# Rescheduling around the first MLP matrix product: scratch tile for the weight-pair sums, norm insertion points, early product order, and pacing of the adaLN columns in the conv layer

A Trainium2 kernel in Tile, reviewed for correctness before it was run.

## The reference

~~~python
import jax, jax.numpy as jnp
from jax import lax
import numpy as np
D_MODEL = 1024
BATCH = 1
SEQ = 1024
DEPTH = 2
N_MIXERS = 2
CONV_WIDTH = 31
HGRN_HEADS = 8
HGRN_DK = D_MODEL // HGRN_HEADS
HGRN_DV = D_MODEL // HGRN_HEADS
FORGET_DIM = HGRN_HEADS * HGRN_DK
CHUNK = 64
D_FF = 4 * D_MODEL
N_CONV_LAYERS = (DEPTH + 1) // 2
N_HGRN_LAYERS = DEPTH // 2
EPS = 1e-6
kernel_name = "hybrid_conformer_hgrn2_adaln_encoder"
def rms_norm(x, g):
    xf = x.astype(jnp.float32)
    y = xf * lax.rsqrt(jnp.mean(xf * xf, axis=-1, keepdims=True) + EPS)
    return (y * g.astype(jnp.float32)).astype(x.dtype)
def layer_norm(x, g, b):
    xf = x.astype(jnp.float32)
    mu = jnp.mean(xf, axis=-1, keepdims=True)
    xc = xf - mu
    y = xc * lax.rsqrt(jnp.mean(xc * xc, axis=-1, keepdims=True) + EPS)
    return (y * g.astype(jnp.float32) + b.astype(jnp.float32)).astype(x.dtype)
def modulate(h, shift, scale):
    return h * (1 + scale[:, None, :]) + shift[:, None, :]
def hgrn_lower_bounds(lb_logits):
    p = jax.nn.softmax(lb_logits.astype(jnp.float32), axis=0)
    return jnp.cumsum(p, axis=0) - p[0:1]
def conformer_conv(h, w_in, dw_w, dw_b, ln_g, ln_b, w_out):
    a, gate = jnp.split(h @ w_in, 2, axis=-1)
    u = a * jax.nn.sigmoid(gate)
    pad = CONV_WIDTH // 2
    y = lax.conv_general_dilated(
        u, dw_w[:, None, :], window_strides=(1,), padding=[(pad, pad)],
        dimension_numbers=("NWC", "WIO", "NWC"), feature_group_count=D_MODEL)
    y = y + dw_b
    y = jax.nn.silu(layer_norm(y, ln_g, ln_b))
    return y @ w_out
def _chunk_scan(q, logf, k, v):
    _, b_sz, g_sz, c_len, dk = q.shape
    dv = v.shape[-1]
    causal = jnp.tril(jnp.ones((c_len, c_len), dtype=bool))
    def step(state, xs):
        qc, lfc, kc, vc = xs
        bcum = jnp.cumsum(lfc, axis=2)
        o_inter = jnp.einsum("bgtk,bgkv->bgtv", qc * jnp.exp(bcum), state)
        diff = bcum[:, :, :, None, :] - bcum[:, :, None, :, :]
        decay = jnp.exp(jnp.where(causal[:, :, None], diff, -jnp.inf))
        scores = jnp.einsum("bgtk,bgtsk,bgsk->bgts", qc, decay, kc)
        o = o_inter + jnp.einsum("bgts,bgsv->bgtv", scores, vc)
        b_last = bcum[:, :, -1:, :]
        new_state = jnp.exp(b_last[:, :, 0, :])[..., None] * state + jnp.einsum(
            "bgsk,bgsv->bgkv", kc * jnp.exp(b_last - bcum), vc)
        return new_state, o
    state0 = jnp.zeros((b_sz, g_sz, dk, dv), jnp.float32)
    _, out = lax.scan(step, state0, (q, logf, k, v))
    return out
def hgrn2_mixer(h, w_in, lb, gn_g, w_out):
    b_sz, s_len, _ = h.shape
    n_c = s_len // CHUNK
    q, z_f, z_b, v, g = jnp.split(h @ w_in, 5, axis=-1)
    q = jax.nn.silu(q.astype(jnp.float32))
    def dirs(t_fwd, t_bwd):
        t = jnp.stack([t_fwd, t_bwd[:, ::-1]], axis=2).astype(jnp.float32)
        t = t.reshape(b_sz, n_c, CHUNK, 2 * HGRN_HEADS, -1)
        return jnp.transpose(t, (1, 0, 3, 2, 4))
    q2 = dirs(q, q)
    v2 = dirs(v, v)
    z2 = dirs(z_f, z_b)
    lb_h = jnp.tile(lb.astype(jnp.float32).reshape(HGRN_HEADS, HGRN_DK), (2, 1))[None, None, :, None, :]
    logf = jnp.logaddexp(jnp.log(lb_h), jnp.log1p(-lb_h) + jax.nn.log_sigmoid(z2))
    k2 = (1 - lb_h) * jax.nn.sigmoid(-z2)
    out = _chunk_scan(q2, logf, k2, v2)
    out = jnp.transpose(out, (1, 0, 3, 2, 4)).reshape(b_sz, s_len, 2, HGRN_HEADS, HGRN_DV)
    o = out[:, :, 0] + out[:, ::-1, 1]
    o = o * lax.rsqrt(jnp.mean(o * o, axis=-1, keepdims=True) + EPS)
    o = o * gn_g.astype(jnp.float32).reshape(HGRN_HEADS, HGRN_DV)
    o = o.reshape(b_sz, s_len, D_MODEL).astype(h.dtype) * jax.nn.silu(g)
    return o @ w_out
def sq_relu_mlp(h, w1, w2):
    a = jax.nn.relu(h @ w1)
    return (a * a) @ w2
def setup_inputs(seed: int = 0) -> dict:
    key = jax.random.key(seed)
    ks = jax.random.split(key, 20)
    f32 = jnp.float32
    D = D_MODEL
    def nrm(k, shape, scale):
        return jax.random.normal(k, shape, f32) * scale
    return {
        "x": nrm(ks[0], (BATCH, SEQ, D), 1.0),
        "c": nrm(ks[1], (BATCH, D), 1.0),
        "norm1_g": 1.0 + nrm(ks[2], (DEPTH, D), 0.05),
        "norm2_g": 1.0 + nrm(ks[3], (DEPTH, D), 0.05),
        "ada_w": nrm(ks[4], (DEPTH, D, 6 * D), 0.5 * D ** -0.5),
        "ada_b": nrm(ks[5], (DEPTH, 6 * D), 0.01),
        "mlp_w1": nrm(ks[6], (DEPTH, D, D_FF), D ** -0.5),
        "mlp_w2": nrm(ks[7], (DEPTH, D_FF, D), D_FF ** -0.5),
        "conv_w_in": nrm(ks[8], (N_CONV_LAYERS, D, 2 * D), D ** -0.5),
        "conv_dw_w": nrm(ks[9], (N_CONV_LAYERS, CONV_WIDTH, D), CONV_WIDTH ** -0.5),
        "conv_dw_b": nrm(ks[10], (N_CONV_LAYERS, D), 0.01),
        "conv_ln_g": 1.0 + nrm(ks[11], (N_CONV_LAYERS, D), 0.05),
        "conv_ln_b": nrm(ks[12], (N_CONV_LAYERS, D), 0.01),
        "conv_w_out": nrm(ks[13], (N_CONV_LAYERS, D, D), D ** -0.5),
        "hgrn_w_in": nrm(ks[14], (N_HGRN_LAYERS, D, 5 * D), D ** -0.5),
        "hgrn_lb_logits": nrm(ks[15], (DEPTH, FORGET_DIM), 0.5),
        "hgrn_gn_g": 1.0 + nrm(ks[16], (N_HGRN_LAYERS, D), 0.05),
        "hgrn_w_out": nrm(ks[17], (N_HGRN_LAYERS, D, D), D ** -0.5),
        "final_g": 1.0 + nrm(ks[18], (D,), 0.05),
    }
def reference(x, c, norm1_g, norm2_g, ada_w, ada_b, mlp_w1, mlp_w2, conv_w_in, conv_dw_w, conv_dw_b,
              conv_ln_g, conv_ln_b, conv_w_out, hgrn_w_in, hgrn_lb_logits, hgrn_gn_g, hgrn_w_out, final_g):
    cond = jax.nn.silu(c)
    lb_all = hgrn_lower_bounds(hgrn_lb_logits)
    for i in range(DEPTH):
        mod = (cond @ ada_w[i] + ada_b[i]).astype(x.dtype)
        sh1, sc1, g1, sh2, sc2, g2 = jnp.split(mod, 6, axis=-1)
        h = modulate(rms_norm(x, norm1_g[i]), sh1, sc1)
        j = i // N_MIXERS
        if i % N_MIXERS == 0:
            y = conformer_conv(h, conv_w_in[j], conv_dw_w[j], conv_dw_b[j], conv_ln_g[j], conv_ln_b[j],
                               conv_w_out[j])
        else:
            y = hgrn2_mixer(h, hgrn_w_in[j], lb_all[i], hgrn_gn_g[j], hgrn_w_out[j])
        x = x + g1[:, None, :] * y
        h = modulate(rms_norm(x, norm2_g[i]), sh2, sc2)
        x = x + g2[:, None, :] * sq_relu_mlp(h, mlp_w1[i], mlp_w2[i])
    return rms_norm(x, final_g)
_drawn_inputs = setup_inputs
def setup_inputs(seed=0):
    import zlib
    import numpy as np
    out = dict(_drawn_inputs(seed))
    spreads = {}
    factors = {'norm1_g': 3.638,
     'conv_dw_b': 8.0,
     'conv_ln_g': 4.896,
     'conv_ln_b': 8.0,
     'hgrn_lb_logits': 6.935,
     'hgrn_gn_g': 6.413}
    for name, (base, spread) in spreads.items():
        noise = np.random.default_rng([zlib.crc32(name.encode()), seed]).standard_normal(out[name].shape)
        drawn = base * np.exp(spread * noise) if base else spread * noise
        out[name] = __import__('jax').numpy.asarray(drawn.astype(out[name].dtype))
    for name, factor in factors.items():
        out[name] = (out[name] * factor).astype(out[name].dtype)
    return out
~~~

## The kernel before

This version passed the check below.

Parts that the change does not touch are left out, as marked.

~~~python
import itertools
import concourse.bass as bass
import numpy as np
from concourse import mybir
F32 = mybir.dt.float32
F32R = mybir.dt.float32r
U8 = mybir.dt.uint8
I32 = mybir.dt.int32
AF = mybir.ActivationFunctionType
ALU = mybir.AluOpType
P = 128
D = 1024
T = 1024
NB = D // P
H = 512
NH = 8
FF = 4 * D
KW = 31
PAD = KW // 2
EPS = 1e-6
C = 128
NC = T // C
LEVELS = [1, 2, 4, 8, 16, 32, 64]
GATES = [[], [0], [], [1], [], [2], [], [3], [4, 5, 6, 7]]
QUOTA = [5] + [17] * 7 + [5, 10, 10, 10, 10, 10, 13]
NORM = 3
VSPLIT = 72
AT = [(1, 0, 8), (2, 0, 5), (2, 0, 6)]
DN = 202
DV = 172
NWIN = 3
G = 256
NG = D // G
PASS = [range(0, 5), range(5, 8)]
KEPT = [3, 4]
SHIFTS = [(j, t) for j in range(NWIN) for t in range(-1, 5)
          if any(0 <= P * t + p - DV * j + PAD < DV + KW - 1 for p in range(P))]
CPOOL = (5, 6, 7)
OA = [(0, 4), (2, 0), (2, 1)]
OB = [(0, 1, 3), (1, 2, 0), (1, 2, 1)]
NPAIR = FF // P // 2
KH = NB // 2
ORDER = [1, 2, 5, 6, 3, 7, 4]
CB = 3
READY = 4
EARLY = 2
EORDER = [5, 3, 6, 7, 4]
ORDER2 = [1, 5, 6, 3, 7, 2, 4]
NT = NPAIR // 2
OUTS = {1: [(0, 1)], 5: [(1, 0)], 6: [(0, 0)], 3: [(0, 0)], 7: [(1, 0), (1, 1)], 2: [(0, 1)], 4: [(1, 1)]}
SN = [(2, 1), (2, 2), (2, 4)]
SQ = [(1, 1), (1, 2), (1, 4)]
KEEP = 3
QT = 256
AW = 8
PW = [("co", 3), ("co", 4)]
_VECS = [("c", 8), ("norm1_g", 16), ("norm2_g", 16), ("conv_dw_b", 8), ("conv_ln_g", 8), ("conv_ln_b", 8),
         ("hgrn_lb_logits", 16), ("hgrn_gn_g", 8), ("final_g", 8)]
VOFF = {}
_o = 0
for _n, _c in _VECS:
    VOFF[_n] = _o
    _o += _c
NVEC = _o
class K:
    def __init__(self, tc, ins, out):
        self.tc, self.nc, self.ins, self.out = tc, tc.nc, ins, out
        self.uid = self.ndg = 0
        self.pin = self.pins = False
        self.turn = {"acc": 0, "aux": 0}
        self.pq = self.kept = None
    def nm(self, s):
        self.uid += 1
        return f"{s}_{self.uid}"
    def t512(self, s="t"):
        return self.tp.tile([P, H], F32, tag="t", name=self.nm(s))
    def bank(self, tag):
        self.turn[tag] = (self.turn[tag] + 1) % 4
        pool = self.pq if self.pq is not None and self.turn[tag] == 3 else self.pp
        return pool.tile([P, H], F32, tag=tag, name=self.nm(tag))
# ... lines 81 to 84 left out
    def plan(self):
        i = self.ins
        L = []
# ... lines 88 to 96 left out
        for ps in range(len(PASS)):
            for g in range(NG):
                for k in range(0, NB, 2):
                    L.append((("ci", ps, g, k // 2), [w_in[:, k + i, :, g * G:(g + 1) * G] for i in range(2)], "whole"))
# ... lines 101 to 126 left out
    def raw(self):
        return self.wp.tile([P, 1024], F32, tag="raw", name=self.nm("raw"), bufs=4)
# ... lines 129 to 144 left out
    def prep(self, upto):
        while self.wnext <= min(upto, len(self.wlist) - 1):
# ... lines 147 to 150 left out
            if kind == "pair" and key[2] == 0:
                self.prep_early(key[1])
                continue
            raws = self.raws.pop(key)
            self.wready[key] = {"std": self.prep_std, "spill": self.prep_std, "again": self.prep_again,
                                "whole": self.prep_std,
                                "pair": self.prep_pair}[kind](key, aps, raws, kind)
            self.wnext += 1
    def wtiles(self, key):
        pool, tag = self.extra.get(key, ("wp", "w"))
        bufs = {} if key in self.extra else {"bufs": 6}
        return [getattr(self, pool).tile([P, 1024], F32R, tag=tag, name=self.nm(t), **bufs) for t in ("wh", "wl")]
    def prep_std(self, key, aps, raws, kind):
        nc = self.nc
        raw = raws[0]
        n = aps[0].shape[-1]
        wh, wl = self.wtiles(key)
        nc.scalar.copy(out=wh, in_=raw)
        eng = nc.gpsimd if key in PW else nc.vector
        eng.tensor_tensor(out=wl, in0=raw, in1=wh.bitcast(F32), op=ALU.subtract)
        if kind == "whole":
            return wh, wl
        if kind == "spill":
            self.wdram[key] = [self.dp.tile([P, 1024], F32, tag=t, name=t) for t in (self.nm("wd"), self.nm("wd"))]
            for d, w in zip(self.wdram[key], (wh, wl)):
                nc.sync.dma_start(out=d, in_=w.bitcast(F32))
        return [(wh[:, k * n:(k + 1) * n], wl[:, k * n:(k + 1) * n]) for k in range(1024 // n)]
    def prep_again(self, key, aps, raws, kind):
        w = self.wtiles(key)
        for t, d in zip(w, self.wdram[key[:2]]):
            self.nc.sync.dma_start(out=t.bitcast(F32), in_=d)
        return [tuple(t[:, k * P:(k + 1) * P] for t in w) for k in range(NB)]
    def pair(self, raws):
        nc = self.nc
        r1, r2 = (r.rearrange("p (k n) -> p k n", n=2 * P) for r in raws)
        a11, a21, a12, a22 = (r[:, :, j * P:(j + 1) * P] for r in (r1, r2) for j in range(2))
        s1 = self.t512("s1").rearrange("p (k n) -> p k n", n=P)
        ops = {}
        src = {1: a11, 2: a12, 5: s1, 6: a11, 3: a12, 7: a21, 4: a22}
        sums = [(s1, a21, a22, ALU.add), (a21, a11, a21, ALU.subtract), (a11, s1, a11, ALU.subtract),
                (a12, a12, a11, ALU.subtract)]
        need = {1: 0, 2: 0, 5: 2, 6: 3}
        def run(i):
            while 4 - len(sums) < need.get(i, 4):
                out, a, b, op = sums.pop(0)
                nc.gpsimd.tensor_tensor(out=out, in0=a, in1=b, op=op)
            w = self.wp.tile([P, 2, KH * P], F32R, tag="w", name=self.nm("wp"), bufs=6)
            hi, lo = (w[:, j].rearrange("p (k n) -> p k n", n=P) for j in range(2))
            nc.scalar.copy(out=hi, in_=src[i])
            nc.vector.tensor_tensor(out=lo, in0=src[i], in1=hi.bitcast(F32), op=ALU.subtract)
            ops[i] = w
        return ops, run
    def prep_pair(self, key, aps, raws, kind):
        ops, run = self.pair(raws)
        for i in ORDER:
            run(i)
        return ops
    def prep_early(self, layer):
        self.fetch(self.wnext + EARLY - 1)
        pairs = []
        for p in range(EARLY):
            key = ("w1", layer, p)
            pairs.append(self.pair(self.raws.pop(key)))
            self.wready[key] = pairs[p][0]
        self.wnext += EARLY
        self.early = [(p, i) for p in range(EARLY) for i in ORDER[:2]] + [(p, i) for i in EORDER for p in range(EARLY)]
        self.pairs = pairs
        self.prep_next(2 * EARLY)
    def prep_next(self, n=1):
        for _ in range(n):
            if self.early:
                p, i = self.early.pop(0)
                self.pairs[p][1](i)
                if i == EORDER[-1]:
                    self.pairs[p] = None
    def weights(self, key, ahead=2):
        if ahead:
            self.prep(self.windex[key] + ahead)
# ... lines 229 to 241 left out
    def mm3_paced(self, ps, w, acts, swap=False):
        n = len(acts)
        for k in range(n):
            hi, lo = acts[k] if swap else (acts[k][:, 0], acts[k][:, 1])
            wh, wl = w[k]
            for i, (a, b) in enumerate(((wh, hi), (wh, lo), (wl, hi))):
                m = self.nc.tensor.matmul(ps, a, b, start=(k == 0 and i == 0), stop=(k == n - 1 and i == 2))
                if self.pin or self.pins and k + i == 0:
                    self.tc.keep_in_program_order(m)
                    self.pin = False
                yield
    def split(self, dst, src, eng=None):
        self.nc.scalar.copy(out=dst[:, 0], in_=src)
        return (eng or self.nc.vector).tensor_tensor(out=dst[:, 1], in0=src, in1=dst[:, 0].bitcast(F32),
                                                     op=ALU.subtract)
    def setup(self):
        nc, cp = self.nc, self.cp
        self.vec = cp.tile([P, NVEC], F32, name="vec")
        nc.sync.dma_start(out=self.vec, in_=self.ins["vecs"])
        self.adab = cp.tile([P, 96], F32, name="adab")
        nc.sync.dma_start(out=self.adab, in_=self.ins["adab"])
        self.ident = cp.tile([P, P], F32, name="ident")
        nc.sync.dma_start(out=self.ident, in_=self.ins["ident"])
        self.ones_d = cp.tile([P, P], F32, name="ones_d")
        nc.vector.memset(self.ones_d, 1.0 / D)
        self.ones_c = cp.tile([P, 1], F32, name="ones_c")
        nc.vector.memset(self.ones_c, 1.0)
        self.ones_m = cp.tile([P, P], F32, name="ones_m")
        nc.vector.memset(self.ones_m, 1.0)
        self.mod = cp.tile([P, 2, 6, NB], F32, name="mod")
        self.AB = cp.tile([P, 2, 2, NB], F32, name="AB")
        self.cond = cp.tile([P, NB], F32, name="cond")
# ... lines 274 to 279 left out
    def setup_late(self):
        nc, sp = self.nc, self.sp
        n = len(SHIFTS)
        xr = [self.xp.tile([P, T], F32R, tag="x", name=self.nm("xr")) for _ in range(NB)]
        self.F = [xr[i][:, 0:H].rearrange("p (e c f) -> p e c f", e=2, c=2) for i in range(n)]
        self.ukept = [t[:, H:].rearrange("p (e n) -> p e n", e=2) for t in xr]
        self.Gm = sp.tile([P, 2, 2, DV], F32R, name="Gm")
# ... lines 287 to 296 left out
        self.W = sp.tile([P, 2, D], F32, name="W")
        dw, fw = self.raw()[0:KW], self.t512("fw")[0:KW, 0:2 * P]
        nc.sync.dma_start(out=dw, in_=self.ins["dw"])
        nc.sync.dma_start(out=fw, in_=self.ins["fw"])
# ... lines 301 to 305 left out
    def load_masks(self):
        nc = self.nc
        self.masks = self.sp.tile([P, len(LEVELS), P], U8, name="masks", bufs=1)
# ... lines 309 to 311 left out
    def lower_bounds(self):
        nc, cp = self.nc, self.cp
        l0, l1 = self.V("hgrn_lb_logits", 0), self.V("hgrn_lb_logits", 1)
        w = cp.tile([P, 5, NB], F32, name="lbw")
# ... lines 316 to 328 left out
    def ada_tile(self, bufs):
        if bufs == "raw":
            return self.raw()
        if bufs:
            return self.sp.tile([P, D], F32, tag="aw", name=self.nm("aw"), bufs=bufs)
        return self.hp.tile([P, D], F32, tag="h", name=self.nm("aw"))
    def cond_rows(self, bufs):
        nc = self.nc
        out = self.sp.tile([P, D], F32, tag="cond", name=self.nm("cond"), bufs=1) if bufs else self.ada_tile(bufs)
# ... lines 338 to 340 left out
        self.kept = self.dp.tile([1, D], F32, name="kept")
        for s in range(2):
            c, v = (self.t512(t)[0:1] for t in ("c", "silu"))
            nc.sync.dma_start(out=c, in_=self.ins["c"][:, self.hs(s)])
            nc.scalar.activation(out=v, in_=c, func=AF.Sigmoid)
# ... lines 346 to 351 left out
    def ada(self, layer, part, cond, tile, eng="vector", late=False, ahead=0):
# ... lines 353 to 359 left out
        for b in range(NB):
# ... lines 361 to 363 left out
            if b + ahead < NB:
                raws.append(load(b + ahead))
            raw = raws.pop(0)
            m = self.mod[:, layer, part, b:b + 1]
            if eng == "vector":
# ... lines 369 to 372 left out
            else:
# ... lines 374 to 377 left out
                if late:
                    self.tc.keep_in_program_order(i)
            if eng == "vector" or layer == part // 2 == 0:
                self.ada_done(layer, part, m, b, 1)
            elif b == NB - 1:
# ... lines 383 to 385 left out
    def ada_pe(self, layer, part):
# ... lines 387 to 396 left out
        for j in range(2):
            row = self.t512("row")[0:1]
            nc.scalar.copy(out=row, in_=ps[j][0:1])
            rows += [row[:, i * P:(i + 1) * P] for i in range(4)]
# ... lines 401 to 404 left out
    def ada_done(self, layer, part, src, b, n, eng=None):
        nc = self.nc
        o = (layer * 6 + part) * NB + b
        m = self.mod[:, layer, part, b:b + n]
        eng = eng or nc.vector
        eng.tensor_tensor(out=m, in0=src, in1=self.adab[:, o:o + n], op=ALU.add)
        if part in (1, 4):
# ... lines 412 to 434 left out
    def newton(self, ps, n=4):
        w = self.rp.tile([P, 3, 8], F32, tag="r", name=self.nm("rw"))
# ... lines 437 to 440 left out
    def spread(self, r, bank=None, pin=False):
        nc = self.nc
        n = r.shape[-1]
        d = self.t512("d")
        out = (bank or self.aux)()[:, 0:n * P]
        for j in range(n):
            c = slice(j * P, (j + 1) * P)
# ... lines 448 to 458 left out
    def sumsq(self, srcs, npool=0, late=False):
# ... lines 460 to 462 left out
        for i in sorted(range(len(srcs)), key=lambda i: (i % n, i)):
            if i < n:
                sq = self.qp.tile([P, H], F32, tag="sq", name=self.nm("sq"))
            else:
                sq = self.t512("sq")
            nc.scalar.activation(out=sq, in_=srcs[i], func=AF.Square)
            eng, acc = (nc.vector, a) if i < n else (nc.gpsimd, pa)
# ... lines 470 to 480 left out
    def stages(self, srcs, npool=0, ps=None, bank=None, pool=None):
# ... lines 482 to 484 left out
        for i, x in enumerate(srcs):
            sq = (pool.tile([P, H], F32, tag="sq", name=self.nm("sq"), bufs=6) if pool and i else
                  self.qp.tile([P, H], F32, tag="sq", name=self.nm("sq")))[:, 0:n]
# ... lines 488 to 493 left out
        def sums():
            st["ps"] = (bank or self.aux)() if ps is None else ps
            self.token_sums(st["ps"], acc, True)
        def spread():
# ... lines 498 to 507 left out
    def mod_scale(self, layer, n, s, b, r):
        t = self.t512("h")
        i = self.nc.vector.scalar_tensor_tensor(out=t, in0=self.x[b][:, self.hs(s)],
                                                scalar=self.AB[:, layer, n, b:b + 1], in1=r, op0=ALU.mult, op1=ALU.mult)
        return t, i
    def mod_split(self, layer, n, b, t):
        shift = self.gcol(layer, 3 * n, b)
        h = self.hp.tile([P, 2, H], F32R, tag="h", name=self.nm("h"))
# ... lines 516 to 532 left out
    def pieces(self, pool, tag, bufs):
        t = [pool.tile([P, 2, H], F32, tag=tag, name=self.nm("ts"), bufs=bufs) for _ in range(KH // 2)]
        return [t[k // 2][:, k % 2] for k in range(KH)]
    def two(self):
        return self.sp.tile([P, 2, H], F32, tag="c", name=self.nm("c"), bufs=CB)
    def mlp_norm(self, layer, s, r, B):
# ... lines 539 to 551 left out
        def split(src, shifts):
            res = []
            for k in range(KH):
                h = self.hp.tile([P, 2, H], F32R, tag="h", name=self.nm("h"))
# ... lines 556 to 567 left out
        d = self.rp.tile([P, KH], F32, tag="dsh", name=self.nm("dsh"), bufs=1)
# ... lines 569 to 587 left out
        def low():
            src, h, sh = late.pop(0)
            hi = h[:, 0].bitcast(F32)
            if sh is None:
# ... lines 592 to 595 left out
        for i, make, src, sh, tag in todo:
            B[i] = []
            for k in range(KH):
# ... lines 599 to 601 left out
                h = pool.tile([P, 2, H], F32R, tag=tag, name=self.nm("h"), **bufs)
# ... lines 603 to 617 left out
    def start(self):
# ... lines 619 to 632 left out
        h = [[self.hp.tile([P, 2, H], F32R, tag="h", name=self.nm("h")) for _ in range(NB)] for _ in range(2)]
        def scale(b, s, c):
            t = self.t512("h")[:, c]
            nc.vector.scalar_tensor_tensor(out=t, in0=self.x[b][:, self.hs(s)][:, c], scalar=self.AB[:, 0, 0, b:b + 1],
                                           in1=rs[s][:, c], op0=ALU.mult, op1=ALU.mult)
            return b, s, c, t
        def split(b, s, c, t):
# ... lines 640 to 642 left out
            nc.vector.scalar_tensor_tensor(out=lo, in0=t, scalar=bias, in1=hi.bitcast(F32),
                                           op0=ALU.add, op1=ALU.subtract)
        first = (PASS[0].stop - 4) * P
        self.prep(0)
        parts = [(b, s, c) for b in range(NB) for s, c in ((0, slice(0, H)), (1, slice(0, first)))]
        parts += [(b, 1, slice(first, H)) for b in range(NB)]
        ts = []
        for n in range(len(parts) + 3):
# ... lines 651 to 661 left out
    def conv_in(self, ps, g, h, U):
# ... lines 663 to 676 left out
        for t, bank in banks.items():
            w = self.t512("u")
            nc.scalar.activation(out=w[:, 0:G], in_=bank[:, G:], func=AF.Sigmoid)
            nc.vector.tensor_tensor(out=w[:, G:], in0=bank[:, 0:G], in1=w[:, 0:G], op=ALU.mult)
            if t in KEPT:
                u = self.ukept[g * len(KEPT) + KEPT.index(t)]
            else:
                u = self.sp.tile([P, 2, G], F32R, tag="u", name=self.nm("u"), bufs=4)
# ... lines 685 to 688 left out
    def mbank(self):
        return self.mu.tile([P, H], F32, tag="mu", name=self.nm("mu"))
    def forward(self, s, g, U):
        nc = self.nc
        Y = []
        for j in range(NWIN):
            ps = self.aux()
            ts = [(i, 4 * s + t) for i, (w, t) in enumerate(SHIFTS) if w == j and 0 <= 4 * s + t < NB]
            for c in range(2):
                out = ps[:, c * G:(c + 1) * G]
                for n, (i, t) in enumerate(ts):
# ... lines 700 to 703 left out
                    nc.tensor.matmul(out, fl, hi, start=False, stop=(n == len(ts) - 1))
            p, q = (self.t512(n).rearrange("p (c n) -> p c n", c=2) for n in "pq")
            sp = ps.rearrange("p (c n) -> p c n", c=2)
            for out, c in ((p, 0), (q, 1)):
# ... lines 708 to 711 left out
            y = self.sp.tile([P, 2, 2, G], F32R, tag="Y", name=self.nm("Y"), bufs=3)
# ... lines 713 to 715 left out
    def backward(self, s, g, Y, ys, sums):
# ... lines 717 to 725 left out
        for b in range(G // P):
            y = self.yp.tile([P, H], F32, tag="y", name=self.nm("y"))
# ... lines 728 to 730 left out
            if n == 1:
                sums.append(self.qp.tile([P, H], F32, tag="sq", name=self.nm("ysum")))
# ... lines 733 to 735 left out
    def conv_norm(self, ys, sums, s, z):
        nc = self.nc
        mu = self.mbank()
        for i, t in enumerate((sums[0], ys[NB - 2], ys[NB - 1])):
            nc.tensor.matmul(mu, self.ones_d, t, start=(i == 0), stop=(i == 2))
        m = self.t512("mu")
        nc.scalar.copy(out=m, in_=mu)
        a = [None, None]
        for b in sorted(range(NB), key=lambda b: (b % len(CPOOL), b in CPOOL)):
# ... lines 745 to 748 left out
            sq = (self.t512("sq") if a[pool] or pool else self.qp.tile([P, H], F32, tag="sq", name=self.nm("sq")))
# ... lines 750 to 764 left out
        def scale(b):
            i = nc.vector.scalar_tensor_tensor(out=ys[b], in0=ys[b], scalar=self.V("conv_ln_g")[:, b:b + 1], in1=r,
                                               op0=ALU.mult, op1=ALU.mult)
            if b:
                pin(i)
            t = self.t512("sg")
            nc.scalar.activation(out=t, in_=ys[b], func=AF.Sigmoid, bias=self.V("conv_ln_b")[:, b:b + 1])
            ts.append(t)
        def swish(b):
            pin(nc.vector.scalar_tensor_tensor(out=ts[b], in0=ys[b], scalar=self.V("conv_ln_b")[:, b:b + 1], in1=ts[b],
                                               op0=ALU.add, op1=ALU.mult))
        def split(b):
            z.append(self.hp.tile([P, 2, H], F32R, tag="h", name=self.nm("z")))
            i = self.split(z[b], ts[b], nc.gpsimd if b % 2 else None)
            if not b % 2:
                pin(i)
        for b in range(NB + 2):
            for n, f in enumerate((scale, swish, split)):
                if 0 <= b - n < NB:
                    f(b - n)
            yield
    def conv_layer(self, h):
        nc, tc = self.nc, self.tc
        z = [[], []]
        with tc.tile_pool(name="y", bufs=2 * NB) as self.yp:
            Y, S, U = [[], []], [[], []], {}
            norm = iter(())
            with tc.tile_pool(name="conv", bufs=1) as self.sp:
                self.setup_late()
                cond = self.sp.tile([P, D], F32, name="condc")
                nc.sync.dma_start(out=cond, in_=self.kept.broadcast_to([P, D]))
                gen = itertools.chain(*(self.ada(0, part, cond, self.raw, "vector", ahead=1) for part in (2, 4, 3)))
                prev = None
                for ps in range(2):
                    for g in range(NG):
                        ci = self.conv_in(ps, g, h, U)
                        def go():
                            next(ci)
                            for _ in range((0, 2, 2, 2, 1, 0, 0, 0)[ps * NG + g]):
                                next(gen, None)
                            for _ in range(ps):
                                next(norm, None)
                        go()
                        if prev:
                            F = self.forward(*prev, U)
                        go()
                        go()
                        if prev:
                            self.backward(*prev, F, Y[prev[0]], S[prev[0]])
                            if prev == (0, NG - 1):
                                norm = self.conv_norm(Y[0], S[0], 0, z[0])
                        go()
                        prev = (ps, g)
                F = self.forward(*prev, U)
                self.x = [self.xp.tile([P, T], F32, tag="x", name=self.nm("x")) for _ in range(NB)]
                for s in range(2):
                    self.load_x(s)
                for _ in norm:
                    pass
                self.backward(*prev, F, Y[1], S[1])
            with tc.tile_pool(name="convout", bufs=6) as self.sp:
                norm = self.conv_norm(Y[1], S[1], 1, z[1])
                with tc.high_priority():
                    for _ in range(6):
                        next(norm)
                def step():
                    for _ in range(2):
                        with tc.high_priority():
                            next(norm, None)
                self.out_proj("co", z, 0, 0, step=step)
                for _ in norm:
                    pass
        for _ in gen:
            raise AssertionError
        return z
# ... lines 840 to 847 left out
    def hidden(self, layer, B, step=lambda: None, among={}):
        nc = self.nc
        A = {i: [self.dp.tile([P, T], F32, tag=t, name=t) for t in (self.nm("hid") for _ in range(NT))]
             for i in ORDER2}
        st = {}
        def evict(ps):
            e = self.t512("e")
            nc.scalar.copy(out=e, in_=ps)
            return e
# ... lines 857 to 862 left out
        def sub(a, b, out=None):
            out = self.qp.tile([P, H], F32, tag="sq", name=self.nm("t")) if out is None else out
            nc.gpsimd.tensor_tensor(out=out, in0=a, in1=b, op=ALU.subtract)
            return out
        def begin(p, i):
            d = st.setdefault(p, {"done": set()})
            if p < EARLY:
                self.prep_next()
                if (p, i) == (1, EORDER[3]):
                    self.fetch(self.windex["w1", layer, EARLY])
                ahead = (p, i) == (0, EORDER[4])
                d["w", i] = self.weights(("w1", layer, p), EARLY if ahead else 0)[i]
            else:
                d["w", i] = self.weights(("w1", layer, p), 1 if p < NPAIR - 1 else 0)[i]
# ... lines 877 to 893 left out
            nc.tensor.matmul(ps, wh, lo, start=False, stop=False, skip_group_check=True)
            nc.tensor.matmul(ps, wl, hi, start=False, stop=(k == KH - 1), skip_group_check=True)
        def end(p, i):
            d = st[p]
            done = d["done"]
            done.add(i)
            if i in (1, 5, 6, 7):
                d["e", i] = evict(d["bank", {6: 1, 7: 1}.get(i, i)])
            if i == 2:
                d["c"] = self.two()
                d["b12"] = put(d["bank", 2], d["e", 1], d["c"][:, 0])
            elif i in (3, 6) and {3, 6} <= done:
                d["b11"] = put(d["bank", 5], d["e", 6], d["c"][:, 1])
                store(p, 1, d["b11"])
                d["t1"] = sub(d["b12"], d["b11"])
                store(p, 5, d["t1"])
            elif i == 7:
                d["c"] = self.two()
                d["b21"] = put(d["bank", 1], d["e", 5], d["c"][:, 0])
                store(p, 2, d["b21"])
            elif i == 4:
                b22 = put(d["bank", 4], d["e", 7], d["c"][:, 1])
                store(p, 3, b22)
                t2 = sub(b22, d["t1"])
                store(p, 6, t2)
                store(p, 4, sub(d["b21"], t2))
                store(p, 7, sub(b22, d["b12"], d["b12"]))
                step()
        def product(p, i):
            begin(p, i)
            for k in range(KH):
                products(p, i, k)
            end(p, i)
        for p in range(EARLY):
            for i in ORDER[:2]:
                product(p, i)
        for i in EORDER:
            for p in range(EARLY):
                begin(p, i)
            for k in range(KH):
                for p in range(EARLY):
                    products(p, i, k)
            for p in range(EARLY):
                end(p, i)
        for p in range(EARLY, NPAIR):
            for i in ORDER:
                product(p, i)
        return A
    def output(self, layer, A, mid, step=lambda n: None):
        nc = self.nc
        w2 = self.ins["mlp_w2"][layer].rearrange("(t e k p) n -> t k p e n", p=P, k=2, e=2)
        seq = [(i, t) for i in ORDER2 for t in range(NT)]
        last = layer == 1
        NL = len(seq) - (NT if last else 0)
        R, R1 = {}, {}
        raws, sums, ops = {}, {}, {}
        a3 = lambda x: x.rearrange("p (e n) -> p e n", e=2)
        def wload(t, o, k, dst, pin=True):
            i = nc.sync.dma_start(out=a3(dst), in_=w2[t, k][:, :, o * H:(o + 1) * H])
            if pin:
                self.tc.keep_in_program_order(i)
            return dst
        def hold():
            return self.hp.tile([P, T], F32, tag="h", name=self.nm("hold"))
        def aload(i, t, early):
            a = self.raw() if early else self.two().rearrange("p e n -> p (e n)")
            nc.sync.dma_start(out=a, in_=A[i][t])
            return a
        def load(i, t, early=False):
            if i == 1:
                R1[t] = wload(t, 0, 0, hold(), t >= READY)
            elif i == 5:
                R[t] = wload(t, 1, 0, hold())
            raw = {5: (1, 1), 3: (0, 1), 7: (1, 0), 2: (0, 1), 4: (1, 1)}.get(i)
            raws[i, t] = aload(i, t, early), raw and wload(t, *raw, self.raw())
        def add(i, t):
            act, raw = raws.pop((i, t))
            out, a, b, op = {1: (R1.get(t), None, None, None), 5: (R.get(t), R.get(t), raw, ALU.add),
                             6: (R.get(t), R.get(t), R1.get(t), ALU.subtract),
                             3: (R.get(t), raw, R.get(t), ALU.subtract),
                             7: (R1.get(t), R1.get(t), raw, ALU.subtract)}.get(i, (raw, None, None, None))
# ... lines 975 to 977 left out
        def split2(src, pl, tag, bufs):
            hi, lo = (pl.tile([P, T], F32R, tag=tag, name=self.nm("o"), **bufs) for _ in range(2))
# ... lines 980 to 982 left out
        def split(i, t):
            act, w = sums.pop((i, t))
            ops[i, t] = split2(w, self.wp, "w", {"bufs": 6}), split2(act, self.sp, "hx", {"bufs": 12})
        def products(ps, w, act, k, first, stop, n=H):
            (wh, wl), (hi, lo) = w, act
            for j in range(4):
                c = slice(k * H + j * P, k * H + (j + 1) * P)
                m = nc.tensor.matmul(ps[j], wh[:, c], hi, start=first, stop=False, skip_group_check=True)
                if self.pin:
                    self.tc.keep_in_program_order(m)
# ... lines 993 to 1013 left out
        for n, (i, t) in enumerate(seq[:NL]):
# ... lines 1015 to 1023 left out
            norm(0, 0, fs, SN, i, t, self.acc)
            w, (ah, al) = ops.pop((i, t))
            for k in range(2):
                c = self.hs(k)
# ... lines 1028 to 1037 left out
        for q in range(2):
            cols = slice(H + q * QT, H + (q + 1) * QT)
            ps = [(self.aux if q else self.acc)()[:, 0:QT] for _ in range(4)]
            for t in range(NT):
                if q == 0:
                    load(i, t)
                    add(i, t)
                    act, w = sums.pop((i, t))
                    W[t] = split2(w, self.hp, "h", {})
                else:
                    act = aload(i, t, False)
                    norm(1, slice(H, H + QT), fs, SQ, q, t, self.acc)
                a = self.sp.tile([P, 2, 2, QT], F32R, tag="hx", name=self.nm("o"), bufs=12)
# ... lines 1051 to 1057 left out
    def hgrn_in(self, hd, h, out, among={}):
# ... lines 1059 to 1071 left out
        F = [sp.tile([P, T], F32, tag="e4", name=self.nm("F"), bufs=3) for _ in range(2)]
        KK = [sp.tile([P, T], F32, tag="k4", name=self.nm("K"), bufs=5) for _ in range(2)]
        QQ = sp.tile([P, 2, T], F32, tag="q8", name=self.nm("QQ"), bufs=1)
        q = sp.tile([P, T], F32, tag="e4", name=self.nm("q"), bufs=3)
        def forget(d, s):
            ps = yield from proj(1 + d, s)
            f = F[d][:, self.hs(s)]
            nc.scalar.activation(out=f, in_=ps, func=AF.Sigmoid)
            k = self.t512("k")
            nc.scalar.activation(out=k, in_=ps, func=AF.Sigmoid, scale=-1.0)
            nc.vector.tensor_scalar(out=f, in0=f, scalar1=self.lbc[:, col], scalar2=self.lb[:, col],
# ... lines 1083 to 1097 left out
        for s in range(2):
            ks.append(self.t512("ks"))
            nc.vector.tensor_tensor(out=ks[s], in0=KK[0][:, self.hs(s)], in1=KK[1][:, self.hs(s)], op=ALU.add)
        out.update(F=F, KK=KK, QQ=QQ, q=q, ks=ks)
    def values(self, hd, h, V):
        V += [self.sp.tile([P, NC, P], F32, tag="v4", name=self.nm("V"), bufs=3) for _ in range(2)]
# ... lines 1104 to 1121 left out
    def scan(self, hd, e):
        nc, sp = self.nc, self.sp
        F, KK, QQ, q, ks, V = (e[n] for n in ("F", "KK", "QQ", "q", "ks", "V"))
        V = V[hd % 2]
        ST = sp.tile([P, T], F32, tag="s4", name=self.nm("ST"))
# ... lines 1127 to 1134 left out
        A, B = KK
        dec = [(F[0], 0), (F[1], 0)]
        for li, c in enumerate(LEVELS):
# ... lines 1138 to 1152 left out
            N = sp.tile([P, T], F32, tag="k4", name=self.nm("K"), bufs=5)
# ... lines 1154 to 1165 left out
            A = N
# ... lines 1167 to 1170 left out
            if li == 0:
                nt, noff = sp.tile([P, T], F32, tag="s4", name=self.nm("T2")), 0
            elif li == 1:
                nt, noff = self.t512("T4"), 0
            elif li == 2:
                nt, noff = self.t512("T8"), 0
            else:
                nt, noff = dec[0][0], dec[0][1] + 4 * nb
# ... lines 1179 to 1188 left out
        TC = lambda d, n: self.view(dec[d][0], dec[d][1] + n, [[1, 1]])
        Sb = sp.tile([P, NC, P], F32, tag="s4", name=self.nm("Sb"))
        Sf = self.t512("Sf").rearrange("p (n v) -> p n v", v=P)
        def turn(d, grp):
            ps = self.aux()
            for i, n in enumerate(grp):
                nc.tensor.transpose(ps[:, i * C:(i + 1) * C], (A, B)[d][:, n * C:(n + 1) * C], self.ident)
            kt = self.t512("kt")
            nc.scalar.copy(out=kt[:, 0:len(grp) * C], in_=ps[:, 0:len(grp) * C])
            return kt
        def states(d, grp, kt):
            S = (Sf, Sb)[d]
# ... lines 1201 to 1234 left out
        var = self.rp.tile([P, NC], F32, tag="var", name=self.nm("var"), bufs=2)
# ... lines 1236 to 1253 left out
    def head_norm(self, hd, var):
        nc = self.nc
        w = self.rp.tile([P, 2, NC], F32, tag="hw", name=self.nm("hw"), bufs=2)
        r, q = w[:, 0], w[:, 1]
        self.newton_rsqrt(r, var, q)
        for s in range(2):
            o = self.t512("o")
            k = slice(4 * s, 4 * s + 4)
            nc.vector.tensor_tensor(out=o.rearrange("p (n v) -> p n v", v=P),
# ... lines 1263 to 1268 left out
    def gate(self, hd, h):
        nc = self.nc
        w = self.weights(("hi", hd, 4))
        for s in range(2):
            ps = self.acc()
            yield from self.mm3_paced(ps, w, h[s])
            g = self.t512("g")
            nc.scalar.activation(out=g, in_=ps, func=AF.Sigmoid)
            first = (hd, s) not in self.begun
            out = self.M[hd][:, self.hs(s)] if first else g
            nc.vector.scalar_tensor_tensor(out=out, in0=ps, scalar=self.V("hgrn_gn_g")[:, hd:hd + 1], in1=g,
                                           op0=ALU.mult, op1=ALU.mult)
            if first:
                self.begun.add((hd, s))
            else:
# ... lines 1284 to 1296 left out
    def hgrn_layer(self, h):
# ... lines 1298 to 1303 left out
        for hd in range(NH + 1):
            e = {}
            if hd < NH:
                self.M.append(self.xp.tile([P, T], F32, tag="x", name=self.nm("m")))
            if hd:
                self.O.append(self.M[hd] if hd < NH else
                              self.sp.tile([P, T], F32, tag="e4", name=self.nm("o"), bufs=3))
# ... lines 1311 to 1338 left out
        for s in range(2):
            for b in range(NB):
                hh = self.hp.tile([P, 2, H], F32R, tag="h", name=self.nm("z"))
# ... lines 1342 to 1344 left out
    def finish(self, s, r=None, npool=NB):
# ... lines 1346 to 1355 left out
        if npool:
            rs = self.t512("r")[:, 0:r.shape[-1]]
            nc.scalar.copy(out=rs, in_=r)
        for b in range(NB):
# ... lines 1360 to 1365 left out
    def build(self):
        tc, nc = self.tc, self.nc
        self.plan()
        with tc.tile_pool(name="cp", bufs=1) as self.cp, tc.tile_pool(name="xp", bufs=NB) as self.xp, \
                tc.tile_pool(name="hp", bufs=2 * NB) as self.hp, tc.tile_pool(name="wp", bufs=3) as self.wp, \
                tc.tile_pool(name="tp", bufs=5) as self.tp, tc.tile_pool(name="rp", bufs=4) as self.rp, \
                tc.tile_pool(name="dp", bufs=1, space=bass.MemoryType.DRAM) as self.dp:
            self.x = [self.xp.tile([P, T], F32, tag="x", name=self.nm("x")) for _ in range(NB)]
            with tc.tile_pool(name="pp", bufs=3, space=bass.MemoryType.PSUM) as self.pp:
                self.squares(True)
                with tc.tile_pool(name="mu", bufs=2, space=bass.MemoryType.PSUM) as self.mu:
                    with tc.tile_pool(name="start", bufs=AW) as self.sp:
# ... lines 1378 to 1380 left out
                with tc.tile_pool(name="pq", bufs=1, space=bass.MemoryType.PSUM) as self.pq:
                    self.rest(z)
    def squares(self, on):
        if on:
            self.qpool = self.tc.tile_pool(name="sq", bufs=3)
# ... lines 1386 to 1388 left out
    def rest(self, z):
        tc, nc = self.tc, self.nc
        B = {}
        with tc.tile_pool(name="mlp0", bufs=1) as self.sp:
# ... lines 1393 to 1395 left out
            A = self.hidden(0, B, lambda: next(gen, None), self.norm_among(0, 1, B, OB))
# ... lines 1397 to 1411 left out
    def part2(self, h2):
        tc, nc = self.tc, self.nc
        spill = [self.dp.tile([P, T], F32, name=f"spill{b}") for b in range(NB)]
        for b in range(NB):
            nc.sync.dma_start(out=spill[b], in_=self.x[b])
        with tc.tile_pool(name="hgrn", bufs=2) as self.sp:
# ... lines 1418 to 1420 left out
        self.x = [self.xp.tile([P, T], F32, tag="x", name=self.nm("x")) for _ in range(NB)]
        for b in range(NB):
            nc.sync.dma_start(out=self.x[b], in_=spill[b])
        B = {}
        with tc.tile_pool(name="mlp1", bufs=1) as self.sp:
            self.out_proj("ho", z, 1, 0)
            self.out_proj("ho", z, 1, 1, among=self.norm_among(1, 0, B, OA))
            A = self.hidden(1, B, among=self.norm_among(1, 1, B, OB))
# ... lines 1429 to 1431 left out
_INS = ["mlp_w1", "mlp_w2", "conv_w_in", "conv_w_out", "hgrn_w_in", "hgrn_w_out"]
# ... lines 1433 to 1462 left out
def kernel(**inputs):
# ... lines 1464 to 1468 left out
    aps = {n: nc.dram_tensor(f"in_{n}", a.shape, mybir.dt.from_np(a.dtype), kind="ExternalInput").ap()
           for n, a in arrays.items()}
    out = nc.dram_tensor("out", (D, T), F32, kind="ExternalOutput").ap()
# ... lines 1472 to 1476 left out
~~~

## The change

The change evens out engine load around the seven-product MLP and the convolution. The scratch tile of the weight-pair sums leaves the shared five-slot ring for a slot of its own, and all four sums are issued with product 5 so that one buffer is enough. The second-half norm is placed at later or tighter points among the first products, and the two early pairs run products 7 and 4 one after the other, so each eviction overlaps the next product. In the conv layer the adaLN column work is spread at one step per quarter instead of bunched in the first pass.

~~~diff
--- before.py
+++ after.py
@@ -36,9 +36,9 @@
 SHIFTS = [(j, t) for j in range(NWIN) for t in range(-1, 5)
           if any(0 <= P * t + p - DV * j + PAD < DV + KW - 1 for p in range(P))]
 CPOOL = (5, 6, 7)
 OA = [(0, 4), (2, 0), (2, 1)]
-OB = [(0, 1, 3), (1, 2, 0), (1, 2, 1)]
+OB = [(0, 2, 1), (1, 1, 3), (1, 2, 0)]
 NPAIR = FF // P // 2
 KH = NB // 2
 ORDER = [1, 2, 5, 6, 3, 7, 4]
 CB = 3
@@ -183,14 +183,14 @@
     def pair(self, raws):
         nc = self.nc
         r1, r2 = (r.rearrange("p (k n) -> p k n", n=2 * P) for r in raws)
         a11, a21, a12, a22 = (r[:, :, j * P:(j + 1) * P] for r in (r1, r2) for j in range(2))
-        s1 = self.t512("s1").rearrange("p (k n) -> p k n", n=P)
+        s1 = self.sp.tile([P, H], F32, tag="s1", name=self.nm("s1"), bufs=1).rearrange("p (k n) -> p k n", n=P)
         ops = {}
         src = {1: a11, 2: a12, 5: s1, 6: a11, 3: a12, 7: a21, 4: a22}
         sums = [(s1, a21, a22, ALU.add), (a21, a11, a21, ALU.subtract), (a11, s1, a11, ALU.subtract),
                 (a12, a12, a11, ALU.subtract)]
-        need = {1: 0, 2: 0, 5: 2, 6: 3}
+        need = {1: 0, 2: 0}
         def run(i):
             while 4 - len(sums) < need.get(i, 4):
                 out, a, b, op = sums.pop(0)
                 nc.gpsimd.tensor_tensor(out=out, in0=a, in1=b, op=op)
@@ -797,11 +797,12 @@
                 prev = None
                 for ps in range(2):
                     for g in range(NG):
                         ci = self.conv_in(ps, g, h, U)
+                        first = [1, 0, 0, 0]
                         def go():
                             next(ci)
-                            for _ in range((0, 2, 2, 2, 1, 0, 0, 0)[ps * NG + g]):
+                            for _ in range(1 if ps or g else first.pop()):
                                 next(gen, None)
                             for _ in range(ps):
                                 next(norm, None)
                         go()
@@ -926,16 +927,19 @@
             end(p, i)
         for p in range(EARLY):
             for i in ORDER[:2]:
                 product(p, i)
-        for i in EORDER:
+        for i in EORDER[:3]:
             for p in range(EARLY):
                 begin(p, i)
             for k in range(KH):
                 for p in range(EARLY):
                     products(p, i, k)
             for p in range(EARLY):
                 end(p, i)
+        for i in EORDER[3:]:
+            for p in range(EARLY):
+                product(p, i)
         for p in range(EARLY, NPAIR):
             for i in ORDER:
                 product(p, i)
         return A
~~~

## The check

The check is the build for the chip, then a run in the instruction-level simulator with its race detector on. The run must end, and the outputs must be finite and agree with the reference within bounds. The ways it can end:

A. it passes
B. a data race: two accesses to the same memory (SBUF, PSUM or DRAM) that nothing orders, a PSUM bank conflict among them
C. a semaphore race: a wait that different increments can meet, or an increment or clear that is not ordered with a wait and can change what the wait sees
D. deadlock or hang: instructions wait on each other for ever, whether the build finds the cycle, the simulator stops, or the run times out
E. NaN or inf turns up in an output or on the way
F. wrong values: finite, but they differ from the reference by more than the check allows
G. a read of memory that was never written or still holds another tile's data, or an access out of bounds
H. the build refuses the kernel: no space, an operand or instruction that the hardware rules do not allow, or a check of the builder such as low-precision accumulation
I. the chip stops the program with an error

## The review, before the run

**`s1` in a one-slot tag.** `prep_early` calls `self.pair` twice, so two `s1` tiles exist before either is written. Slots are given at first write, so what counts is the live range.
- With `need = {1: 0, 2: 0}`, `run(5)` pops all four sums. The writer of `s1` (first sum) and its readers (third sum, plus the scalar copy and vector subtract of product 5) all sit inside one `run(5)` call.
- `self.early` runs (0,5) completely before (1,5), so the live ranges of the two early tiles do not overlap.
- In steady state `prep_pair` has the same shape. In `prep_pair` too, `s1` of pair p+1 waits only for the third sum and the split of product 5 of pair p, whose `w` slot is freed by earlier matmuls.
- The old `need` kept `s1` alive until product 6 or 3, so the two edits belong together.

**Sum values.** The order is `s1 = a21+a22`, `a21 = a11-a21`, `a11 = s1-a11`, `a12 = a12-a11`. Products 1 and 2 read the original `a11` and `a12` first in both `ORDER` and `self.early`. Products 5, 6, 3, 7 and 4 all come after the four sums, so the arithmetic is unchanged.

**Which pool `self.sp` is.** `pair` takes `self.sp` when called but may write the tile later. The w1 pairs follow the out-projection weights. They appear to be reached first by the prep ahead in the second token half, inside `mlp0` or `mlp1`, which also enclose `hidden`. The first half in `convout` should reach only the reloaded weights. The plan lines are not shown.

**SBUF space.** Each MLP pool grows by 2 KiB. The visible tags are `c` 3×4 and `hx` 12×4, so 60 KiB becomes 62. The `y` and `conv` pools together are about 66.7 KiB over the same base (32 + 3×4 + 4×2 + 8 + 4 + 2.7). It fits unless hidden MLP tags exceed roughly 4 KiB.

**Early product order.** `begin` is still called in the order (0,7), (1,7), (0,4), (1,4).
- The `fetch` at (1,7) and the ahead-prep at (0,4) fire at the same places in that sequence.
- `prep_next` runs four items ahead: 4 + 10 pops drain the 14 items by `begin(1,6)`. Every `[i]` is present when it is read.

**`c` ring, three slots.** Four tiles are wanted: b12/b11 and b21/b22 for each of two pairs. The fourth, at `end(1,7)`, waits for `end(0,4)`. That was already so, because the ends ran in the same order. `product(0,4)` no longer interleaves with (1,4), so the releasing work comes sooner.

**`t` ring, five slots.** At (1,7) the live tiles are e5 and e7 for at most two pairs. Removing `s1` only loosens this ring.

**PSUM banks.** Moving `OB` puts the spread before `begin(1,2)`, and `step()` at `end(0,4)` now precedes `begin(1,4)`. The four-turn rotation can therefore send different tiles to the single `pq` bank of each tag. The longest holder is bank (1,1), kept until `end(1,7)`, which needs `end(0,4)`. A cycle would need (0,4)'s bank to wait for that same slot. No such wait appears for the plausible tag choices, but the allocation lines are hidden. This place deserves the least trust.

**`OB` keys.** (0,2,1), (1,1,3) and (1,2,0) are each met once, in increasing order, in the first `product` loop. That is before product 5 first needs the second token half.

**Conv pacing.** At ps=0, g=0 the four `go()` calls pop 0, 0, 0, 1. The other seven groups give 4 each, so there are 29 `next(gen)` calls against 28 before. Three parts of eight blocks need about 27, so the `AssertionError` guard stays quiet. The generator ends in group (1,3), before `condc` closes and before the gate is used. One call per `go` with one raw tile held ahead is the pattern the old (1,0) group already used on the four `raw` slots.

**Ordering and races.** Tile derives the semaphores and the change adds none by hand. The in-place sums on `raw` are tracked accesses.

A 0.80, B 0.01, C 0.01, D 0.07, E 0.01, F 0.01, G 0.02, H 0.06, I 0.01

Forecast: A

## The result

The version passed the check.

## An earlier try

An earlier version of this change was refused by the build:

~~~text
ValueError: Not enough space for pool "conv" with 34.6875 kb per partition, max_allocated=0 in MemoryType.SB. There was 33.28125 kb per partition left
  Pool allocated at kernel.py:792
  line 1477, in kernel: K(tc, aps, out).build()
  line 1373, in build: with tc.tile_pool(name="cp", bufs=1) as self.cp, tc.tile_pool(name="xp", bufs=NB) as self.xp, \
~~~

From that version to this one:

~~~diff
--- before.py
+++ after.py
@@ -178,24 +178,24 @@
     def prep_again(self, key, aps, raws, kind):
         w = self.wtiles(key)
         for t, d in zip(w, self.wdram[key[:2]]):
             self.nc.sync.dma_start(out=t.bitcast(F32), in_=d)
         return [tuple(t[:, k * P:(k + 1) * P] for t in w) for k in range(NB)]
     def pair(self, raws):
         nc = self.nc
         r1, r2 = (r.rearrange("p (k n) -> p k n", n=2 * P) for r in raws)
         a11, a21, a12, a22 = (r[:, :, j * P:(j + 1) * P] for r in (r1, r2) for j in range(2))
-        s1 = self.t512("s1").rearrange("p (k n) -> p k n", n=P)
+        s1 = self.sp.tile([P, H], F32, tag="s1", name=self.nm("s1"), bufs=1).rearrange("p (k n) -> p k n", n=P)
         ops = {}
         src = {1: a11, 2: a12, 5: s1, 6: a11, 3: a12, 7: a21, 4: a22}
         sums = [(s1, a21, a22, ALU.add), (a21, a11, a21, ALU.subtract), (a11, s1, a11, ALU.subtract),
                 (a12, a12, a11, ALU.subtract)]
-        need = {1: 0, 2: 0, 5: 2, 6: 3}
+        need = {1: 0, 2: 0}
         def run(i):
             while 4 - len(sums) < need.get(i, 4):
                 out, a, b, op = sums.pop(0)
                 nc.gpsimd.tensor_tensor(out=out, in0=a, in1=b, op=op)
             w = self.wp.tile([P, 2, KH * P], F32R, tag="w", name=self.nm("wp"), bufs=6)
             hi, lo = (w[:, j].rearrange("p (k n) -> p k n", n=P) for j in range(2))
             nc.scalar.copy(out=hi, in_=src[i])
             nc.vector.tensor_tensor(out=lo, in0=src[i], in1=hi.bitcast(F32), op=ALU.subtract)
             ops[i] = w
@@ -1366,19 +1366,19 @@
                 nc.vector.scalar_tensor_tensor(out=x, in0=x, scalar=g[:, b:b + 1], in1=r, op0=ALU.mult, op1=ALU.mult)
             else:
                 nc.gpsimd.tensor_tensor(out=x, in0=x, in1=rs, op=ALU.mult)
             (nc.scalar if b % 2 else nc.sync).dma_start(out=self.out[b * P:(b + 1) * P, self.hs(s)], in_=x)
     def build(self):
         tc, nc = self.tc, self.nc
         self.plan()
         with tc.tile_pool(name="cp", bufs=1) as self.cp, tc.tile_pool(name="xp", bufs=NB) as self.xp, \
                 tc.tile_pool(name="hp", bufs=2 * NB) as self.hp, tc.tile_pool(name="wp", bufs=3) as self.wp, \
-                tc.tile_pool(name="tp", bufs=6) as self.tp, tc.tile_pool(name="rp", bufs=4) as self.rp, \
+                tc.tile_pool(name="tp", bufs=5) as self.tp, tc.tile_pool(name="rp", bufs=4) as self.rp, \
                 tc.tile_pool(name="dp", bufs=1, space=bass.MemoryType.DRAM) as self.dp:
             self.x = [self.xp.tile([P, T], F32, tag="x", name=self.nm("x")) for _ in range(NB)]
             with tc.tile_pool(name="pp", bufs=3, space=bass.MemoryType.PSUM) as self.pp:
                 self.squares(True)
                 with tc.tile_pool(name="mu", bufs=2, space=bass.MemoryType.PSUM) as self.mu:
                     with tc.tile_pool(name="start", bufs=AW) as self.sp:
                         self.setup()
                         h = self.start()
                     z = self.conv_layer(h)
~~~

## Which parts matter

Each of these was run through the same check:

- the change without its part at lines 40 to 40 (from `OB = [(0, 1, 3), (1, 2, 0), (1, 2, 1)]`) of the kernel before: passed the check
- the change without its part at lines 187 to 187 (from `s1 = self.t512("s1").rearrange("p (k n) -> p k n", n=P)`) of the kernel before: passed the check
- the change without its part at lines 192 to 192 (from `need = {1: 0, 2: 0, 5: 2, 6: 3}`) of the kernel before: passed the check

## Why

**Scratch tile `s1`, one slot.** With `need = {1: 0, 2: 0}`, `run(5)` meets the default `need.get(i, 4)` and pops all four sums. The write `(s1, a21, a22, ALU.add)`, the third sum that reads `s1`, and product 5's split therefore sit in one call. `self.early` holds (0,5) before (1,5), so the two early tiles share the slot in turn.

The run without the `need` edit also passed, so the single slot did not depend on it. Under the old table, (0,5) writes pair 0's `s1`, (1,5) comes next and waits for the slot, and (0,3) later issues pair 0's third sum, which frees it. That third sum writes `a11` in place and takes no new tile, so it may run ahead of the waiting write. This fits the pass, though the schedule itself is not shown.

A slip that would close a cycle is to give a later product, say 7, `s1` as its source. The `w` tile of (0,7) is first written after that of (1,5). (1,5) would then wait for `s1`, and the release in (0,7) would stand behind (1,5) (not run).

**Where `s1` lives.** The run with `s1` back in the shared ring passed too, so five `t` slots can carry it. The earlier try kept `s1` in the ring and raised `tp` to `bufs=6`. The build refused pool "conv", which needed 34.6875 kb where 33.28125 were left. The step to this version put `tp` back to 5, a 2 KiB tile less, and so about 35.28 kb left and 0.59 kb spare. `s1` now belongs to whichever pool `self.sp` names when `pair` is called. Had that been `conv`, 2 KiB more would not have fitted.

**Values.** The four sums keep their order, and products 1 and 2 read `a11` and `a12` before them in `ORDER` and in `self.early`. Issuing all sums at product 5 changes no operand of 6, 3, 7 or 4.

**Early product order.** `EORDER[3:]` is `[7, 4]`. The begins still come as (0,7), (1,7), (0,4), (1,4), and so do the ends. The fetch at (1,7) and the prep at (0,4) therefore fall at the same points in that sequence. `self.early` has 14 items. Four go at the start and one at each of the first ten begins, so it is empty by (1,6), before pair 2 is prepared.

**The `c` ring, `CB = 3`.** The tiles are taken at (0,2), (1,2), (0,7) and (1,7). The fourth, at `end(1,7)`, waits for a tile of pair 0. Both of pair 0's tiles are last used in `end(0,4)`, the first of them by `store(p, 7, ...)`, later in code. `product(0,4)` must therefore not need what `end(1,7)` holds. In the old order its matmuls alternated with those of (1,4); now they do not.

**Conv pacing.** `first.pop()` takes from the end, so group (0,0) gives 0, 0, 0, 1. The other seven groups give four each, 29 calls in all against 28 before. Too few calls would have met `for _ in gen: raise AssertionError`.

**Not settled.** The run without the `OB` edit passed, so the norm points were free either way. None of the three part runs leaves out the pacing or the loop split, and none leaves out two parts together. The bank choice in `begin` and the yields of `ada` are in lines left out.

## On a chip

The pass does not show that the change saves time. The Trainium skill's page "SBUF — State Buffer" says a Vector instruction with two SBUF inputs and a GpSimd instruction that reads SBUF exclude each other. The four bunched GpSimd sums and the `lo` subtracts on Vector are such a pair in the code, so they may block one another on a chip; that bears on speed, and no chip run is shown.

## The review in hindsight

The forecast was right. Its main step was tracing live ranges instead of `tile()` calls: "all sit inside one `run(5)` call", together with the count that drains `self.early` by `begin(1,6)`. The count of 29 calls against 28 closed the pacing doubt, and its 66.7 KiB for the `y` and `conv` pools agrees with the 34.6875 kb in the tool text plus 32.

One step was too strong: "so the two edits belong together". It took for granted that one slot needs the new `need` table, and the run without that edit passed. The code pointed to it beforehand: under the old table the release is a GpSimd sum in (0,3) that takes no slot, so it can move ahead of the waiting write in (1,5).

The space paragraph took the `y` and `conv` pools as a known fit and weighed the MLP pools against them. The tool text shows that `conv` is itself tight, with about 0.59 kb spare at five `t` slots.

## What to carry to other kernels

When a scratch tile moves to a one-slot tag, find the instruction that frees it and ask whether that instruction, or anything it depends on, must wait for a slot behind the next writer. If none of them does, overlapping lifetimes in code order need not be fatal, as the run with the old sums table shows. Before adding a slot to a pool that stays open throughout, check every pool opened inside it: here one more 2 KiB slot was refused at a pool the edit did not name. When a generator is paced by hand, count its calls over all trips against the code that checks it is used up.
